# A change to a kernel

A Trainium2 kernel in raw Bass for eight cores. Each change is traced through the code before it is run; then its result is given, and at the end why.

## The inputs

From the reference program:

~~~python
D_MODEL = 1024
BATCH = 4
SEQ = 4096
DEPTH = 1
CHUNK = 64
Q_BLOCK = 128
HEAD_DIM = 64
ROPE_THETA = 10000.0
EPS = 1e-6
N_DIFF_HEADS = 4
DIFF_V_DIM = 2 * HEAD_DIM
DIFF_QK = N_DIFF_HEADS * 2 * HEAD_DIM
DIFF_V = N_DIFF_HEADS * DIFF_V_DIM
N_FOX_HEADS = 8
FOX_W = N_FOX_HEADS * HEAD_DIM
MIX_W = DIFF_V + FOX_W
PROJ_WIDTHS = (DIFF_QK, DIFF_QK, DIFF_V, FOX_W, FOX_W, FOX_W, N_FOX_HEADS)
D_IN = sum(PROJ_WIDTHS)
N_GROUPS = 4
EXPERTS_PER_GROUP = 4
N_EXPERTS = N_GROUPS * EXPERTS_PER_GROUP
TOP_K_IN_GROUP = 2
D_EXPERT = D_MODEL // 2
def setup_inputs(seed: int = 0) -> dict:
    key = jax.random.key(seed)
    ks = jax.random.split(key, 20)
    f32 = jnp.float32
    nrm = lambda k, shape, s: jax.random.normal(k, shape, f32) * s
    gain = lambda k, shape: 1.0 + 0.02 * jax.random.normal(k, shape, f32)
    return {
        "x": jax.random.normal(ks[0], (BATCH, SEQ, D_MODEL), f32),
        "norm_attn_g": gain(ks[1], (DEPTH, D_MODEL)),
        "w_in": nrm(ks[2], (DEPTH, D_MODEL, D_IN), D_MODEL ** -0.5),
        "b_forget": jax.random.uniform(ks[3], (DEPTH, N_FOX_HEADS), f32, 1.0, 4.0),
        "lambda_q1": nrm(ks[4], (DEPTH, HEAD_DIM), 0.1),
        "lambda_k1": nrm(ks[5], (DEPTH, HEAD_DIM), 0.1),
        "lambda_q2": nrm(ks[6], (DEPTH, HEAD_DIM), 0.1),
        "lambda_k2": nrm(ks[7], (DEPTH, HEAD_DIM), 0.1),
        "diff_norm_g": gain(ks[8], (DEPTH, DIFF_V_DIM)),
        "w_out": nrm(ks[9], (DEPTH, MIX_W, D_MODEL), MIX_W ** -0.5),
        "norm_ffn_g": gain(ks[10], (DEPTH, D_MODEL)),
        "router_group_w": nrm(ks[11], (DEPTH, D_MODEL, N_GROUPS), D_MODEL ** -0.5),
        "router_group_b": nrm(ks[12], (DEPTH, N_GROUPS), 0.01),
        "router_expert_w": nrm(ks[13], (DEPTH, D_MODEL, N_EXPERTS), D_MODEL ** -0.5),
        "router_expert_b": nrm(ks[14], (DEPTH, N_EXPERTS), 0.01),
        "w_gate": nrm(ks[15], (DEPTH, N_EXPERTS, D_MODEL, D_EXPERT), D_MODEL ** -0.5),
        "w_up": nrm(ks[16], (DEPTH, N_EXPERTS, D_MODEL, D_EXPERT), D_MODEL ** -0.5),
        "w_down": nrm(ks[17], (DEPTH, N_EXPERTS, D_EXPERT, D_MODEL), D_EXPERT ** -0.5),
        "norm_final_g": gain(ks[18], (D_MODEL,)),
    }
~~~

## The kernel

This version passes the check below. Parts that the changes do not touch are left out, as marked.

~~~python
import numpy as np
import ml_dtypes
from contextlib import ExitStack
import concourse.bass as bass
import concourse.mybir as mybir
from concourse.bass_utils import run_bass_kernel_spmd
F32 = mybir.dt.float32
BF16 = mybir.dt.bfloat16
I32 = mybir.dt.int32
AF = mybir.ActivationFunctionType
ALU = mybir.AluOpType
AX = mybir.AxisListType
EPS = 1e-6
LAM_INIT = 0.8 - 0.6 * 1.0
NEXP = 16
CAP = 512
NSLOT = NEXP * CAP
# ... lines 18 to 23 stand in the diff
    for m in range(4):
        js += ([4 * m, 4 * m + 3] if hf == 0 else [4 * m + 1, 4 * m + 2])
    return js
def other_qtiles(hf):
# ... lines 28 to 31 left out
def own_tile(tk):
    return 8 * (tk // 4) + tk % 4
# ... lines 34 to 48 left out
    last = {st["u"]: g for g, st in enumerate(steps) if st["last"]}
    return units, steps, last
def build():
    nc = bass.Bass("TRN2", target_bir_lowering=False)
    def din(name, shape, dt=F32):
        return nc.dram_tensor(name, list(shape), dt, kind="ExternalInput").ap()
# ... lines 55 to 64 left out
    identf_d = din("identf", [128, 128])
# ... lines 66 to 68 left out
    g_ffn = din("g_ffn", [1, 1024])
# ... lines 70 to 73 left out
    w_out = din("w_out", [1024, 1024])
# ... lines 75 to 78 left out
    wd_d = din("wd", [16, 512, 1024])
    ebase_d = din("ebase", [128, 256])
# ... lines 81 to 86 stand in the diff
        uniq = [0]
        def sb(sc, name, shape, dt):
            uniq[0] += 1
            return sc.enter_context(nc.sbuf_tensor("s%d_%s" % (uniq[0], name), list(shape), dt))
        def sem(sc, name):
            uniq[0] += 1
            return sc.enter_context(nc.semaphore("m%d_%s" % (uniq[0], name)))
        pairs = [es.enter_context(nc.psum_tensor("pair%d" % i, [128, 1024], F32)) for i in range(2)]
        singles = [es.enter_context(nc.psum_tensor("bank%d" % i, [128, 512], F32)) for i in range(4, 8)]
        banks = [pairs[i // 2][:, (i % 2) * 512:(i % 2 + 1) * 512] for i in range(4)] + [b[:, 0:512] for b in singles]
        bcreg = es.enter_context(nc.gpsimd.register("bcreg"))
        br_sp = es.enter_context(nc.sync.register("br_sync"))
        br_act = es.enter_context(nc.scalar.register("br_scalar"))
        br_dve = es.enter_context(nc.vector.register("br_vector"))
        br_pool = es.enter_context(nc.gpsimd.register("br_gpsimd"))
# ... lines 102 to 107 stand in the diff
                last = e.matmul(out=out_ap, lhsT=l, rhs=r, start=(k == 0), stop=(k == n - 1))
            return last
        def w_cols(ap):
            return ap.rearrange("(c p) n -> p c n", p=128)
        def x_rows(n):
            return xb[n * 128:(n + 1) * 128, :]
# ... lines 114 to 117 left out
        def attn_act(e, s, PT):
            for g in range(NS):
# ... lines 120 to 122 left out
                e.activation(out=PT[:, g % RING, :], in_=pairs[g % 2][:, :], func=AF.Exp, scale=0.125).then_inc(s["powered"], 1)
# ... lines 124 to 147 left out
        with ExitStack() as pf:
# ... lines 149 to 170 left out
                    squared = sem(sw, "squared")
                    rooted = sem(sw, "rooted")
                    rs_ok = sem(sw, "rs_ok")
# ... lines 174 to 202 left out
                            def fetch(blk):
                                for n in range(4 * blk, 4 * blk + 4):
                                    if n >= 3:
                                        e.wait_ge(hb_ok, n - 2)
                                    e.dma_start(out=xt[n % 3], in_=x_rows(n)).then_inc(x_in[n % 3], 16)
# ... lines 208 to 378 left out
                    rt = sb(at, "rt", [128, 2], F32)
# ... lines 380 to 387 left out
                        def _(e):
                            e.dma_start(out=maskd[:], in_=maskd_d).then_inc(s["mask_in"], 16)
                            e.dma_start(out=lamt, in_=lam_d.broadcast_to([128, 256])).then_inc(lam_in, 16)
                            e.dma_start(out=gsc[:], in_=dng.broadcast_to([128, 128])).then_inc(gsc_in, 16)
                        @block.gpsimd
                        def _(e):
                            e.memset(zer, 0.0).then_inc(zeroed, 1)
                            e.wait_ge(zeroed, 1)
                            for n in range(NSLOT // 128):
                                e.dma_start(out=xs_d[n * 128:(n + 1) * 128, :], in_=zer).then_inc(xs_clear, 16)
                            e.wait_ge(xs_clear, 16 * (NSLOT // 128))
                        @block.scalar
                        def _(e):
                            e.wait_ge(s["dve_step"], 2)
                            e.activation(out=le[:], in_=ls[:], func=AF.Exp).then_inc(lam_exp, 1)
                            attn_act(e, s, PT)
# ... lines 404 to 406 left out
                            def step(ins):
                                done[0] += 1
                                ins.then_inc(s["dve_step"], 1)
                                e.wait_ge(s["dve_step"], done[0])
# ... lines 411 to 496 left out
                    const_in = sem(fp, "const_in")
# ... lines 498 to 517 left out
                        def _(e):
                            e.dma_start(out=prior[:], in_=prior_d.broadcast_to([128, 64])).then_inc(const_in, 16)
                            e.dma_start(out=tri[:], in_=tri_d).then_inc(const_in, 16)
                            e.dma_start(out=onesf[:], in_=onesf_d).then_inc(const_in, 16)
                        @block.gpsimd
                        def _(e):
                            e.dma_start(out=wK[:], in_=w_cols(w_in[:, 2048:2560])).then_inc(wK_in, 16)
                            e.dma_start(out=wV[:], in_=w_cols(w_in[:, 2560:3072])).then_inc(wV_in, 16)
                            e.dma_start(out=wQ, in_=w_cols(w_in[:, 1536:2048])).then_inc(wQ_in, 16)
# ... lines 527 to 547 left out
                            def step(ins):
                                done[0] += 1
                                ins.then_inc(dve_step, 1)
                                e.wait_ge(dve_step, done[0])
# ... lines 552 to 624 left out
            with ExitStack() as at:
# ... lines 626 to 630 left out
                with nc.Block() as block:
# ... lines 632 to 637 stand in the diff
                    @block.vector
                    def _(e):
                        def weigh(u):
# ... lines 641 to 644 left out
                            e.tensor_tensor(out=Vp[u % 2][:, 0:nk, :].rearrange("p n (z w) -> p n z w", z=2),
                                            in0=V[:, 0:nk, d, :].rearrange("p n (z w) -> p n z w", z=2),
                                            in1=eb[:, i, 0:nk, 2 * d:2 * d + 2].unsqueeze(3).broadcast_to([128, nk, 2, 65]),
                                            op=ALU.mult).then_inc(s["weighted"], 1)
                        def evac(u):
# ... lines 650 to 652 left out
                            e.reciprocal(out=rr[:], in_=ob[:, 64:260:65]).then_inc(s["dve_step"], 1)
                            e.wait_ge(s["dve_step"], u + 1)
                            for z in range(2):
                                for q in range(2):
                                    o0 = (2 * z + q) * 65
                                    last = e.tensor_scalar(out=Otok[:, 2 * i + q, 512 + d * 128 + z * 64:512 + d * 128 + z * 64 + 64],
# ... lines 659 to 675 left out
                    def _(e):
                        def value(g):
# ... lines 678 to 684 left out
                            for k in range(2):
                                for z in range(2):
                                    for q in range(2):
                                        at0 = z * 512 + k * 256 + q * 128
                                        o0 = (2 * z + q) * 65
                                        mm = e.matmul(out=banks[4 + u % 4][:, o0:o0 + 65], lhsT=PT[:, g % RING, at0:at0 + 128],
                                                      rhs=Vp[u % 2][:, st["kb"] + k, z * 65:(z + 1) * 65],
                                                      start=(st["first"] and k == 0 and z == 0 and q == 0),
                                                      stop=(st["last"] and k == 1), skip_group_check=True)
                            mm.then_inc(s["valued"], 1)
                        for g in range(NS + LAG):
                            if g < NS:
                                attn_scores(e, s, KT, QT, g)
                            if g >= LAG:
# ... lines 699 to 708 stand in the diff
            comb = sb(pc, "comb", [128, 16, 16], F32)
# ... lines 710 to 716 stand in the diff
                gbf = sb(c1, "gbf", [128, 1024], F32)
                identf = sb(c1, "identf", [128, 128], F32)
                hm32 = [sb(c1, "hm32%d" % i, [128, 1024], F32) for i in range(2)]
                hmT32 = [sb(c1, "hmT32%d" % i, [128, 8, 128], F32) for i in range(2)]
                Lall = sb(c1, "Lall", [128, 16, 20], F32)
                hmb = sb(c1, "hmb", [128, 16, 1024], BF16)
                def rt(name, shape):
                    return sb(c1, "rt_" + name, shape, F32)
                gmax = rt("gmax", [128, 16])
                gm = rt("gm", [128, 16, 4])
                gd = rt("gd", [128, 16, 4])
                gsum = rt("gsum", [128, 16])
                gw = rt("gw", [128, 16])
# ... lines 730 to 753 stand in the diff
                rooted = sem(c1, "rooted")
                rs_ok = sem(c1, "rs_ok")
# ... lines 756 to 798 stand in the diff
                                keep_o(tk + 1)
                            e.wait_ge(x2_ok, 2 * tk + 2)
# ... lines 801 to 982 stand in the diff
                xgT = [sb(c2, "xgT%d" % i, [128, 8, CAP], BF16) for i in range(2)]
                ysb = [sb(c2, "ysb%d" % i, [128, 1024], F32) for i in range(2)]
# ... lines 985 to 988 left out
                NY = len(ygl)
# ... lines 990 to 1030 left out
                def pe_gate_up(e, s, ex, ft, gq, rhs_of):
# ... lines 1032 to 1038 left out
                    mm_group(e, banks[bu][:], [(wub[b2][:, c, ft * 128:(ft + 1) * 128], rhs_of(c)) for c in range(8)]).then_inc(s["gated"], 1)
# ... lines 1040 to 1044 left out
                def dve_gate(e, s, b2, ft, gq):
                    e.wait_ge(s["silued"], gq + 1)
                    e.wait_ge(s["gated"], 2 * gq + 2)
                    e.tensor_tensor(out=aT[b2][:, ft, :], in0=sg[gq % 2][:], in1=banks[1 if gq % 2 == 0 else 3][:],
                                    op=ALU.mult).then_inc(s["acted"], 1)
                sp = sems_moe("s_")
                xg_in = [sem(c2, "xg_in%d" % i) for i in range(4)]
                xg_turned = sem(c2, "xg_turned")
                xgT_ok = sem(c2, "xgT_ok")
                ys_out = [sem(c2, "ys_out%d" % i) for i in range(2)]
                yg_in = [sem(c2, "yg_in%d" % i) for i in range(NY)]
# ... lines 1056 to 1061 stand in the diff
                def sparse_pool(e):
                    def fetch(ex):
                        for j in range(NJ):
                            q = ex * NJ + j
                            if q >= 4:
                                e.wait_ge(xg_turned, q - 3)
                            e.dma_start(out=xg[q % 4][:], in_=xs_d[q * 128:(q + 1) * 128, :]).then_inc(xg_in[q % 4], 16)
# ... lines 1069 to 1139 left out
                def sparse_pe(e):
                    def turn(ex):
                        for j in range(NJ):
# ... lines 1143 to 1147 left out
                            for c in range(8):
                                last = e.transpose(out=pTv[:, c * 128:(c + 1) * 128], in_=xg[q % 4][:, c * 128:(c + 1) * 128], identity=identb[:])
                            last.then_inc(xg_turned, 1)
                    turn(0)
                    for ex in range(NEXP):
# ... lines 1153 to 1163 left out
                        for j in range(NJ):
                            y = ex * NJ + j
                            for hf in range(2):
                                if y >= 1:
                                    e.wait_ge(sp["y_a"] if hf else sp["y_v"], y)
# ... lines 1169 to 1174 stand in the diff
                    cast_a(e, de, 0, ALL12, 32, 32)
                    for ex in range(NEXP):
                        for tb in range(4):
                            for ft in range(4):
                                act_silu(e, de, (ex * 4 + tb) * 4 + ft)
# ... lines 1180 to 1185 stand in the diff
                            for ft in range(4):
                                gq = (ex * 4 + tb) * 4 + ft
# ... lines 1188 to 1190 left out
                            for tt in range(4):
                                tk = tb * 4 + tt
                                for hf in range(2):
# ... lines 1194 to 1197 left out
                                    e.scalar_tensor_tensor(out=x2[:, tk, hf * 512:(hf + 1) * 512], in0=banks[4 + y % 4][:],
                                                           scalar=comb[:, tk, ex:ex + 1], in1=x2[:, tk, hf * 512:(hf + 1) * 512],
                                                           op0=ALU.mult, op1=ALU.add).then_inc(y_added, 1)
# ... lines 1201 to 1206 stand in the diff
                            if tb == 0:
                                e.wait_ge(de["cast_v"], 6 * ex + 6)
                                e.wait_ge(de["cast_a"], 6 * ex + 6)
                            for ft in range(4):
                                pe_gate_up(e, de, ex, ft, (ex * 4 + tb) * 4 + ft, lambda c: hmT[:, c, tb * 512:(tb + 1) * 512])
# ... lines 1212 to 1219 left out
                with nc.Block() as block:
                    @block.sync
                    def _(e):
                        e.reg_load(br_sp, ovf[0:1, 0:1])
                        with e.If_eq(br_sp, 0):
                            sparse_sp(e)
                            e.nop()
                        with e.Else():
                            dense_sp(e)
                            e.nop()
# ... lines 1230 to 1248 left out
                    def _(e):
                        e.reg_load(br_pool, ovf[0:1, 0:1])
                        with e.If_eq(br_pool, 0):
                            sparse_pool(e)
                            e.nop()
                        with e.Else():
                            e.nop()
# ... lines 1256 to 1268 left out
                squared = sem(c3, "squared")
                rooted = sem(c3, "rooted")
                rs_ok = sem(c3, "rs_ok")
# ... lines 1272 to 1275 left out
                    def _(e):
                        e.dma_start(out=gbn[:], in_=g_fin.broadcast_to([128, 1024])).then_inc(g_in, 16)
                        for tk in range(16):
                            e.wait_ge(ob_ok, tk + 1)
                            e.dma_start(out=out[tk * 128:(tk + 1) * 128, :], in_=ob[tk % 2][:]).then_inc(stored[tk % 2], 16)
                        e.wait_ge(stored[0], 16 * 8)
                        e.wait_ge(stored[1], 16 * 8)
# ... lines 1283 to 1305 left out
    pos = np.arange(4096, dtype=f32)
# ... lines 1307 to 1370 left out
        b, hf = c // 2, c % 2
# ... lines 1372 to 1388 left out
        b, hf = c // 2, c % 2
        out[b, own_tokens(hf)] = res.results[c]["out"]
    return out
~~~

## The check

Each version is built for the chip and then run in the instruction-level simulator with its race detector on. The run must end, and the outputs must be finite and agree with the reference within bounds. A version can fail by a data race, a semaphore race, a deadlock, NaN or inf, wrong values, a read of memory that it has not written, or a refusal by the build. The simulator fills memory that was never written with NaN and refuses most reads of bytes that still belong to an earlier tile. The race detector takes semaphore waits and drains, with what follows from them, as order. Queue order serves between TensorE's matmuls and transposes, except in the row-tile case below; on another engine it does not order a compute instruction's write after an earlier compute instruction's read, whatever the distance. It also counts as data races, when nothing orders them, two engines on one PSUM bank and 32-partition quadrant, reads included; two matmuls from different row tiles of one tiling mode into one bank and quadrant; and two Pool instructions in which different Q7 cores both read or both write the same 16 partitions, the cores being counted from each operand's start partition. A wait on an engine's compute instruction covers its earlier compute instructions. Most reads of SBUF or PSUM bytes last written under another tensor's name are refused, padding included.

## Change 1, to the kernel above

~~~diff
--- before.py
+++ after.py
@@ -18,6 +18,7 @@
 NJ = CAP // 128
 OVF_AT = float(CAP)
 LAG = 3
+SBUF_TOP = 229344
 RING = 8
 def own_qtiles(hf):
     js = []
@@ -81,6 +82,7 @@
     ustrict_d = din("ustrict", [128, 128], BF16)
     onesb_d = din("onesb", [128, 128], BF16)
     xs_d = nc.dram_tensor("xs_scratch", [NSLOT, 1024], BF16).ap()
+    hm_d = nc.dram_tensor("hm_scratch", [2048, 1024], BF16).ap()
     ys_d = nc.dram_tensor("ys_scratch", [NSLOT, 1024], F32).ap()
     out = nc.dram_tensor("out", [2048, 1024], F32, kind="ExternalOutput").ap()
     with ExitStack() as es:
@@ -102,6 +104,8 @@
         br_pe = es.enter_context(nc.tensor.register("br_tensor"))
         identb = sb(es, "identb", [128, 128], BF16)
         Otok = sb(es, "Otok", [128, 16, 1024], BF16)
+        wo = nc.alloc_sbuf_tensor_at("wo_top", [128, 8, 1024], BF16, offset=SBUF_TOP - 16384)
+        wo_in = sem(es, "wo_in")
         def mm_group(e, out_ap, pairs):
             n = len(pairs)
             for k, (l, r) in enumerate(pairs):
@@ -632,6 +636,9 @@
                     @block.sync
                     def _(e):
                         e.dma_start(out=maskf[:], in_=maskf_d).then_inc(s["mask_in"], 16)
+                    @block.gpsimd
+                    def _(e):
+                        e.dma_start(out=wo[:], in_=w_cols(w_out)).then_inc(wo_in, 16)
                     @block.scalar
                     def _(e):
                         attn_act(e, s, PT)
@@ -699,10 +706,6 @@
                                 value(g - LAG)
         with ExitStack() as pc:
             x2 = sb(pc, "x2", [128, 16, 1024], F32)
-            hmT = Otok[:].rearrange("p a b -> p (a b)").rearrange("p (c t) -> p c t", c=8)
-            OTt = [sb(pc, "OTt%d" % i, [128, 8, 128], BF16) for i in range(2)]
-            o_turned = sem(pc, "o_turned")
-            o_kept = sem(pc, "o_kept")
             ovf = sb(pc, "ovf", [128, 1], I32)
             w12 = sb(pc, "w12", [128, 2, 16], F32)
             pos = sb(pc, "pos", [128, 2, 16], I32)
@@ -710,7 +713,7 @@
             junk = sb(pc, "junkc", [128, 1024], BF16)
             ssc = sb(pc, "ssc", [128, 16], F32)
             with ExitStack() as c1:
-                wo = sb(c1, "wo", [128, 8, 1024], BF16)
+                OTt = [sb(c1, "OTt%d" % i, [128, 8, 128], BF16) for i in range(2)]
                 xt = [sb(c1, "xc%d" % i, [128, 1024], F32) for i in range(2)]
                 rw32 = sb(c1, "rw32", [128, 8, 20], F32)
                 rbb = sb(c1, "rbb", [128, 20], F32)
@@ -730,24 +733,22 @@
                 pen = rt("pen", [128, 16, 4])
                 EL = rt("EL", [128, 16, 16])
                 EL2 = rt("EL2", [128, 16, 16])
-                m1 = rt("m1", [128, 16])
-                m2 = rt("m2", [128, 16])
-                oh1 = rt("oh1", [128, 16, 16])
-                oh2 = rt("oh2", [128, 16, 16])
+                m12 = rt("m12", [128, 2, 16])
+                oh = rt("oh", [128, 2, 16, 16])
                 dd = rt("dd", [128, 16])
-                w1 = rt("w1", [128, 16])
-                w2 = rt("w2", [128, 16])
-                slotf = rt("slotf", [128, 16, 16])
-                okf = rt("okf", [128, 16, 16])
-                posf = rt("posf", [128, 2, 16])
+                slotf = rt("slotf", [128, 4, 16])
+                okf = rt("okf", [128, 4, 16])
+                psel = rt("psel", [128, 2, 4, 16])
+                posf = rt("posf", [128, 2, 4])
                 cmax = rt("cmax", [128, 1])
                 Mb = sb(c1, "Mb", [128, 16, 16], BF16)
                 ustrict = sb(c1, "ustrict", [128, 128], BF16)
                 onesb = sb(c1, "onesb", [128, 128], BF16)
                 ebase = sb(c1, "ebase", [128, 16, 16], F32)
-                wo_in = sem(c1, "wo_in")
                 const_in = sem(c1, "const_in")
                 x_in = [sem(c1, "xc_in%d" % i) for i in range(2)]
+                o_turned = sem(c1, "o_turned")
+                o_kept = sem(c1, "o_kept")
                 out_done = sem(c1, "out_done")
                 x2_ok = sem(c1, "x2_ok")
                 squared = sem(c1, "squared")
@@ -756,43 +757,56 @@
                 hm_ok = sem(c1, "hm_ok")
                 hm_turned = sem(c1, "hm_turned")
                 hm_kept = sem(c1, "hm_kept")
-                hmT_ok = sem(c1, "hmT_ok")
                 hmb_ok = sem(c1, "hmb_ok")
+                hm_out = sem(c1, "hm_out")
                 routed = sem(c1, "routed")
-                logit_ok = sem(c1, "logit_ok")
                 rt_step = sem(c1, "rt_step")
                 rt_exp = sem(c1, "rt_exp")
+                diff_ok = sem(c1, "diff_ok")
+                chosen = sem(c1, "chosen")
                 ranked = sem(c1, "ranked")
                 pos_ok = sem(c1, "pos_ok")
                 scattered = sem(c1, "scattered")
-                LG = Lall[:, :, 0:4]
-                LE4 = Lall[:, :, 4:20].rearrange("p t (g e) -> p t g e", g=4)
-                EL4 = EL[:].rearrange("p t (g e) -> p t g e", g=4)
-                STEP_GD, STEP_DD, STEP_MB = 3, 14, 20
-                def bc3(a, n):
-                    return a[:].unsqueeze(2).broadcast_to([128, 16, n])
+                oh1, oh2 = oh[:, 0], oh[:, 1]
+                m1, m2 = m12[:, 0, :], m12[:, 1, :]
+                w1, w2 = w12[:, 0, :], w12[:, 1, :]
                 with nc.Block() as block:
                     @block.sync
                     def _(e):
+                        def fetch(tk):
+                            if tk >= 2:
+                                e.wait_ge(x2_ok, 2 * (tk - 1))
+                            e.dma_start(out=xt[tk % 2][:], in_=x_rows(own_tile(tk))).then_inc(x_in[tk % 2], 16)
+                        fetch(0)
+                        fetch(1)
+                        e.dma_start(out=gbf[:], in_=g_ffn.broadcast_to([128, 1024])).then_inc(const_in, 16)
+                        e.dma_start(out=identf[:], in_=identf_d).then_inc(const_in, 16)
                         e.dma_start(out=rw32[:], in_=w_cols(rw_d)).then_inc(const_in, 16)
                         e.dma_start(out=rbb[:], in_=rb_d.broadcast_to([128, 20])).then_inc(const_in, 16)
-                        e.dma_start(out=gbf[:], in_=g_ffn.broadcast_to([128, 1024])).then_inc(const_in, 16)
-                        e.dma_start(out=identf[:], in_=identf_d).then_inc(const_in, 16)
                         e.dma_start(out=ustrict[:], in_=ustrict_d).then_inc(const_in, 16)
                         e.dma_start(out=onesb[:], in_=onesb_d).then_inc(const_in, 16)
                         e.dma_start(out=ebase[:].rearrange("p a b -> p (a b)"), in_=ebase_d).then_inc(const_in, 16)
                         for tk in range(16):
-                            if tk >= 2:
-                                e.wait_ge(x2_ok, 2 * (tk - 1))
-                            e.dma_start(out=xt[tk % 2][:], in_=x_rows(own_tile(tk))).then_inc(x_in[tk % 2], 16)
+                            if tk + 2 < 16:
+                                fetch(tk + 2)
+                            e.wait_ge(hmb_ok, tk + 1)
+                            e.dma_start(out=hm_d[tk * 128:(tk + 1) * 128, :], in_=hmb[:, tk, :]).then_inc(hm_out, 16)
+                        e.wait_ge(hm_out, 16 * 16)
                     @block.scalar
                     def _(e):
                         def keep_o(tk):
                             e.wait_ge(o_turned, tk + 1)
                             if tk >= 2:
                                 e.wait_ge(out_done, 2 * (tk - 1))
-                            e.activation(out=OTt[tk % 2][:], in_=banks[2 + tk % 2][:].bitcast(BF16).rearrange("p (c t) -> p c t", c=8),
+                            e.activation(out=OTt[tk % 2][:], in_=banks[2].bitcast(BF16).rearrange("p (c t) -> p c t", c=8),
                                          func=AF.Copy).then_inc(o_kept, 1)
+                        def keep_hm(tk):
+                            for k in range(2):
+                                e.wait_ge(hm_turned, 2 * tk + k + 1)
+                                if tk >= 2 and k == 0:
+                                    e.wait_ge(routed, tk - 1)
+                                e.activation(out=hmT32[tk % 2][:, 4 * k:4 * k + 4, :], in_=banks[4 + k].rearrange("p (c t) -> p c t", c=4),
+                                             func=AF.Copy).then_inc(hm_kept, 1)
                         keep_o(0)
                         for tk in range(16):
                             if tk + 1 < 16:
@@ -801,182 +815,174 @@
                             if tk >= 1:
                                 e.wait_ge(squared, tk)
                             e.activation(out=junk[:], in_=x2[:, tk, :], func=AF.Square, accum_out=ssc[:, tk:tk + 1]).then_inc(squared, 1)
-                        e.wait_ge(squared, 16)
-                        e.activation(out=ssc[:], in_=ssc[:], func=AF.Sqrt, scale=1.0 / 1024, bias=EPS).then_inc(rooted, 1)
-                        for tk in range(16):
-                            for k in range(2):
-                                bk = 2 + 2 * (tk % 2) + k
-                                e.wait_ge(hm_turned, 2 * tk + k + 1)
-                                if tk >= 2 and k == 0:
-                                    e.wait_ge(hmT_ok, 2 * (tk - 1))
-                                    e.wait_ge(routed, tk - 1)
-                                e.activation(out=hmT32[tk % 2][:, 4 * k:4 * k + 4, :], in_=banks[bk][:].rearrange("p (c t) -> p c t", c=4),
-                                             func=AF.Copy).then_inc(hm_kept, 1)
-                        e.wait_ge(rt_step, STEP_GD)
+                            e.wait_ge(squared, tk + 1)
+                            e.activation(out=ssc[:, tk:tk + 1], in_=ssc[:, tk:tk + 1], func=AF.Sqrt, scale=1.0 / 1024, bias=EPS).then_inc(rooted, 1)
+                            if tk >= 1:
+                                keep_hm(tk - 1)
+                        keep_hm(15)
+                        e.wait_ge(diff_ok, 2)
                         e.activation(out=gd[:], in_=gd[:], func=AF.Exp).then_inc(rt_exp, 1)
-                        e.wait_ge(rt_step, STEP_DD)
                         e.activation(out=dd[:], in_=dd[:], func=AF.Exp).then_inc(rt_exp, 1)
                     @block.gpsimd
                     def _(e):
-                        e.dma_start(out=wo[:], in_=w_cols(w_out)).then_inc(wo_in, 16)
+                        def scatter(m):
+                            e.wait_ge(pos_ok, m + 1)
+                            e.wait_ge(hmb_ok, 4 * m + 4)
+                            for tk in range(4 * m, 4 * m + 4):
+                                for k in range(2):
+                                    e.indirect_dma_start(out=xs_d[:, :],
+                                                         out_offset=bass.IndirectOffsetOnAxis(ap=pos[:, k, tk:tk + 1], axis=0),
+                                                         in_=hmb[:, tk, :], in_offset=None, bounds_check=bcreg, oob_is_err=False
+                                                         ).then_inc(scattered, 16)
+                        e.reg_mov(bcreg, NSLOT - 1)
                         for tk in range(16):
                             e.wait_ge(hm_ok, tk + 1)
                             e.tensor_copy(out=hmb[:, tk, :], in_=hm32[tk % 2][:]).then_inc(hmb_ok, 1)
-                        e.reg_mov(bcreg, NSLOT - 1)
-                        e.wait_ge(pos_ok, 1)
-                        e.wait_ge(hmb_ok, 16)
-                        for tk in range(16):
-                            for k in range(2):
-                                e.indirect_dma_start(out=xs_d[:, :],
-                                                     out_offset=bass.IndirectOffsetOnAxis(ap=pos[:, k, tk:tk + 1], axis=0),
-                                                     in_=hmb[:, tk, :], in_offset=None, bounds_check=bcreg, oob_is_err=False
-                                                     ).then_inc(scattered, 16)
+                            if tk >= 6 and tk % 4 == 2:
+                                scatter(tk // 4 - 1)
+                        scatter(3)
                         e.wait_ge(scattered, 16 * 32)
                     @block.vector
                     def _(e):
+                        done = [0]
+                        def step(ins):
+                            done[0] += 1
+                            ins.then_inc(rt_step, 1)
+                            e.wait_ge(rt_step, done[0])
+                        def choose(m):
+                            t = slice(4 * m, 4 * m + 4)
+                            e.wait_ge(routed, 4 * m + 4)
+                            step(e.tensor_tensor(out=Lall[:, t, :], in0=banks[6 + m % 2][:, 0:80].rearrange("p (t e) -> p t e", t=4),
+                                                 in1=rbb[:].unsqueeze(1).broadcast_to([128, 4, 20]), op=ALU.add))
+                            step(e.tensor_reduce(out=gmax[:, t], in_=Lall[:, t, 0:4], axis=AX.X, op=ALU.max))
+                            step(e.tensor_tensor(out=gm[:, t, :], in0=Lall[:, t, 0:4],
+                                                 in1=gmax[:, t].unsqueeze(2).broadcast_to([128, 4, 4]), op=ALU.is_equal))
+                            step(e.tensor_scalar(out=pen[:, t, :], in0=gm[:, t, :], scalar1=1.0, scalar2=1e30, op0=ALU.subtract, op1=ALU.mult))
+                            step(e.tensor_tensor(out=EL[:, t, :].rearrange("p t (g e) -> p t g e", g=4),
+                                                 in0=Lall[:, t, 4:20].rearrange("p t (g e) -> p t g e", g=4),
+                                                 in1=pen[:, t, :].unsqueeze(3).broadcast_to([128, 4, 4, 4]), op=ALU.add))
+                            step(e.tensor_reduce(out=m1[:, t], in_=EL[:, t, :], axis=AX.X, op=ALU.max))
+                            step(e.tensor_tensor(out=oh1[:, t, :], in0=EL[:, t, :],
+                                                 in1=m1[:, t].unsqueeze(2).broadcast_to([128, 4, 16]), op=ALU.is_equal))
+                            step(e.scalar_tensor_tensor(out=EL2[:, t, :], in0=oh1[:, t, :], scalar=-1e30, in1=EL[:, t, :],
+                                                        op0=ALU.mult, op1=ALU.add))
+                            step(e.tensor_reduce(out=m2[:, t], in_=EL2[:, t, :], axis=AX.X, op=ALU.max))
+                            step(e.tensor_tensor(out=oh2[:, t, :], in0=EL2[:, t, :],
+                                                 in1=m2[:, t].unsqueeze(2).broadcast_to([128, 4, 16]), op=ALU.is_equal))
+                            e.tensor_tensor(out=Mb[:, t, :], in0=oh1[:, t, :], in1=oh2[:, t, :], op=ALU.add).then_inc(chosen, 1)
+                        def place(m):
+                            t = slice(4 * m, 4 * m + 4)
+                            e.wait_ge(ranked, m + 1)
+                            rank = banks[3][:, 64 * m:64 * m + 64].rearrange("p (a b) -> p a b", a=4)
+                            e.tensor_scalar(out=okf[:], in0=rank, scalar1=float(CAP), scalar2=1.0e6, op0=ALU.is_ge, op1=ALU.mult)
+                            step(e.tensor_tensor(out=slotf[:], in0=rank, in1=ebase[:, t, :], op=ALU.add))
+                            step(e.tensor_tensor(out=slotf[:], in0=slotf[:], in1=okf[:], op=ALU.add))
+                            step(e.tensor_tensor(out=psel[:], in0=oh[:, :, t, :],
+                                                 in1=slotf[:].unsqueeze(1).broadcast_to([128, 2, 4, 16]), op=ALU.mult))
+                            step(e.tensor_reduce(out=posf[:], in_=psel[:], axis=AX.X, op=ALU.add))
+                            e.tensor_copy(out=pos[:, :, t], in_=posf[:]).then_inc(pos_ok, 1)
+                            e.wait_ge(pos_ok, m + 1)
                         for tk in range(16):
                             e.wait_ge(x_in[tk % 2], 16 * (tk // 2 + 1))
                             for hf in range(2):
                                 e.wait_ge(out_done, 2 * tk + hf + 1)
-                                e.tensor_tensor(out=x2[:, tk, hf * 512:(hf + 1) * 512], in0=banks[hf][:],
+                                e.tensor_tensor(out=x2[:, tk, hf * 512:(hf + 1) * 512], in0=banks[hf],
                                                 in1=xt[tk % 2][:, hf * 512:(hf + 1) * 512], op=ALU.add).then_inc(x2_ok, 1)
-                        e.wait_ge(rooted, 1)
-                        e.reciprocal(out=ssc[:], in_=ssc[:]).then_inc(rs_ok, 1)
-                        e.wait_ge(rs_ok, 1)
-                        e.wait_ge(x2_ok, 32)
-                        e.wait_ge(const_in, 16 * 7)
-                        def normed(tk):
+                            if tk == 0:
+                                e.wait_ge(const_in, 16 * 7)
+                            if tk >= 6 and tk % 4 == 2:
+                                choose(tk // 4 - 1)
+                            if tk >= 6 and tk % 4 == 3:
+                                place(tk // 4 - 1)
+                            e.wait_ge(rooted, tk + 1)
+                            e.reciprocal(out=ssc[:, tk:tk + 1], in_=ssc[:, tk:tk + 1]).then_inc(rs_ok, 1)
+                            e.wait_ge(rs_ok, tk + 1)
                             if tk >= 2:
                                 e.wait_ge(hm_turned, 2 * (tk - 1))
                                 e.wait_ge(hmb_ok, tk - 1)
                             e.scalar_tensor_tensor(out=hm32[tk % 2][:], in0=x2[:, tk, :], scalar=ssc[:, tk:tk + 1], in1=gbf[:],
                                                    op0=ALU.mult, op1=ALU.mult).then_inc(hm_ok, 1)
-                        for tk in range(16):
-                            normed(tk)
-                            for k in range(2):
-                                e.wait_ge(hm_kept, 2 * tk + k + 1)
-                                e.tensor_copy(out=hmT[:, 4 * k:4 * k + 4, tk * 128:(tk + 1) * 128],
-                                              in_=hmT32[tk % 2][:, 4 * k:4 * k + 4, :]).then_inc(hmT_ok, 1)
-                            e.wait_ge(routed, tk + 1)
-                            e.tensor_tensor(out=Lall[:, tk, :], in0=banks[6 + tk % 2][:, 0:20], in1=rbb[:], op=ALU.add).then_inc(logit_ok, 1)
-                        e.wait_ge(logit_ok, 16)
-                        e.tensor_reduce(out=gmax[:], in_=LG, axis=AX.X, op=ALU.max).then_inc(rt_step, 1)
-                        e.wait_ge(rt_step, 1)
-                        e.tensor_tensor(out=gm[:], in0=LG, in1=bc3(gmax, 4), op=ALU.is_equal).then_inc(rt_step, 1)
-                        e.wait_ge(rt_step, 2)
-                        e.tensor_tensor(out=gd[:], in0=LG, in1=bc3(gmax, 4), op=ALU.subtract).then_inc(rt_step, 1)
-                        e.wait_ge(rt_exp, 1)
-                        e.tensor_reduce(out=gsum[:], in_=gd[:], axis=AX.X, op=ALU.add).then_inc(rt_step, 1)
-                        e.wait_ge(rt_step, 4)
-                        e.reciprocal(out=gw[:], in_=gsum[:]).then_inc(rt_step, 1)
-                        e.wait_ge(rt_step, 5)
-                        e.tensor_scalar(out=pen[:], in0=gm[:], scalar1=1.0, scalar2=1e30, op0=ALU.subtract, op1=ALU.mult).then_inc(rt_step, 1)
-                        e.wait_ge(rt_step, 6)
-                        e.tensor_tensor(out=EL4, in0=LE4, in1=gm[:].unsqueeze(3).broadcast_to([128, 16, 4, 4]), op=ALU.mult).then_inc(rt_step, 1)
-                        e.wait_ge(rt_step, 7)
-                        e.tensor_tensor(out=EL4, in0=EL4, in1=pen[:].unsqueeze(3).broadcast_to([128, 16, 4, 4]), op=ALU.add).then_inc(rt_step, 1)
-                        e.wait_ge(rt_step, 8)
-                        e.tensor_reduce(out=m1[:], in_=EL[:], axis=AX.X, op=ALU.max).then_inc(rt_step, 1)
-                        e.wait_ge(rt_step, 9)
-                        e.tensor_tensor(out=oh1[:], in0=EL[:], in1=bc3(m1, 16), op=ALU.is_equal).then_inc(rt_step, 1)
-                        e.wait_ge(rt_step, 10)
-                        e.scalar_tensor_tensor(out=EL2[:], in0=oh1[:], scalar=-1e30, in1=EL[:], op0=ALU.mult, op1=ALU.add).then_inc(rt_step, 1)
-                        e.wait_ge(rt_step, 11)
-                        e.tensor_reduce(out=m2[:], in_=EL2[:], axis=AX.X, op=ALU.max).then_inc(rt_step, 1)
-                        e.wait_ge(rt_step, 12)
-                        e.tensor_tensor(out=oh2[:], in0=EL2[:], in1=bc3(m2, 16), op=ALU.is_equal).then_inc(rt_step, 1)
-                        e.wait_ge(rt_step, 13)
-                        e.tensor_tensor(out=dd[:], in0=m2[:], in1=m1[:], op=ALU.subtract).then_inc(rt_step, 1)
+                        choose(3)
+                        place(3)
+                        e.wait_ge(ranked, 5)
+                        step(e.tensor_reduce(out=cmax[:], in_=banks[3][:, 256:272], axis=AX.X, op=ALU.max))
+                        step(e.tensor_scalar(out=ovf[:], in0=cmax[:], scalar1=OVF_AT, scalar2=None, op0=ALU.is_gt))
+                        e.tensor_tensor(out=gd[:], in0=Lall[:, :, 0:4], in1=gmax[:].unsqueeze(2).broadcast_to([128, 16, 4]),
+                                        op=ALU.subtract).then_inc(diff_ok, 1)
+                        e.tensor_tensor(out=dd[:], in0=m2, in1=m1, op=ALU.subtract).then_inc(diff_ok, 1)
                         e.wait_ge(rt_exp, 2)
-                        e.tensor_scalar(out=w1[:], in0=dd[:], scalar1=1.0, scalar2=None, op0=ALU.add).then_inc(rt_step, 1)
-                        e.wait_ge(rt_step, 15)
-                        e.reciprocal(out=w1[:], in_=w1[:]).then_inc(rt_step, 1)
-                        e.wait_ge(rt_step, 16)
-                        e.tensor_tensor(out=w1[:], in0=w1[:], in1=gw[:], op=ALU.mult).then_inc(rt_step, 1)
-                        e.wait_ge(rt_step, 17)
-                        e.tensor_tensor(out=w2[:], in0=dd[:], in1=w1[:], op=ALU.mult).then_inc(rt_step, 1)
-                        e.tensor_copy(out=w12[:, 0, :], in_=w1[:]).then_inc(rt_step, 1)
-                        e.tensor_tensor(out=Mb[:], in0=oh1[:], in1=oh2[:], op=ALU.add).then_inc(rt_step, 1)
-                        e.wait_ge(rt_step, 18)
-                        e.tensor_copy(out=w12[:, 1, :], in_=w2[:]).then_inc(rt_step, 1)
-                        e.wait_ge(ranked, 2)
-                        e.tensor_reduce(out=cmax[:], in_=banks[1][:, 0:16], axis=AX.X, op=ALU.max).then_inc(rt_step, 1)
-                        e.wait_ge(rt_step, 22)
-                        e.tensor_scalar(out=cmax[:], in0=cmax[:], scalar1=OVF_AT, scalar2=None, op0=ALU.is_gt).then_inc(rt_step, 1)
-                        e.wait_ge(rt_step, 23)
-                        e.tensor_copy(out=ovf[:], in_=cmax[:]).then_inc(rt_step, 1)
-                        rank = banks[0][:, 0:256].rearrange("p (a b) -> p a b", a=16)
-                        e.tensor_tensor(out=slotf[:], in0=rank, in1=ebase[:], op=ALU.add).then_inc(rt_step, 1)
-                        e.wait_ge(rt_step, 25)
-                        e.tensor_tensor(out=okf[:], in0=slotf[:], in1=ebase[:], op=ALU.subtract).then_inc(rt_step, 1)
-                        e.wait_ge(rt_step, 26)
-                        e.tensor_scalar(out=okf[:], in0=okf[:], scalar1=float(CAP), scalar2=1.0e6, op0=ALU.is_ge, op1=ALU.mult).then_inc(rt_step, 1)
-                        e.wait_ge(rt_step, 27)
-                        e.tensor_tensor(out=slotf[:], in0=slotf[:], in1=okf[:], op=ALU.add).then_inc(rt_step, 1)
-                        e.wait_ge(rt_step, 28)
-                        e.tensor_tensor(out=okf[:], in0=slotf[:], in1=oh1[:], op=ALU.mult).then_inc(rt_step, 1)
-                        e.wait_ge(rt_step, 29)
-                        e.tensor_reduce(out=posf[:, 0, :], in_=okf[:], axis=AX.X, op=ALU.add).then_inc(rt_step, 1)
-                        e.wait_ge(rt_step, 30)
-                        e.tensor_tensor(out=okf[:], in0=slotf[:], in1=oh2[:], op=ALU.mult).then_inc(rt_step, 1)
-                        e.wait_ge(rt_step, 31)
-                        e.tensor_reduce(out=posf[:, 1, :], in_=okf[:], axis=AX.X, op=ALU.add).then_inc(rt_step, 1)
-                        e.wait_ge(rt_step, 32)
-                        e.tensor_copy(out=pos[:], in_=posf[:]).then_inc(pos_ok, 1)
-                        e.tensor_tensor(out=oh1[:], in0=oh1[:], in1=bc3(w1, 16), op=ALU.mult).then_inc(rt_step, 1)
-                        e.tensor_tensor(out=oh2[:], in0=oh2[:], in1=bc3(w2, 16), op=ALU.mult).then_inc(rt_step, 1)
-                        e.wait_ge(rt_step, 34)
-                        e.tensor_tensor(out=comb[:], in0=oh1[:], in1=oh2[:], op=ALU.add)
+                        step(e.tensor_reduce(out=gsum[:], in_=gd[:], axis=AX.X, op=ALU.add))
+                        step(e.reciprocal(out=gw[:], in_=gsum[:]))
+                        step(e.tensor_scalar(out=w1, in0=dd[:], scalar1=1.0, scalar2=None, op0=ALU.add))
+                        step(e.reciprocal(out=w1, in_=w1))
+                        step(e.tensor_tensor(out=w1, in0=w1, in1=gw[:], op=ALU.mult))
+                        step(e.tensor_tensor(out=w2, in0=dd[:], in1=w1, op=ALU.mult))
+                        step(e.tensor_tensor(out=oh[:], in0=oh[:], in1=w12[:].unsqueeze(3).broadcast_to([128, 2, 16, 16]), op=ALU.mult))
+                        step(e.tensor_tensor(out=comb[:], in0=oh1, in1=oh2, op=ALU.add))
                     @block.tensor
                     def _(e):
                         def turn_o(tk):
-                            if tk >= 2:
-                                e.wait_ge(o_kept, tk - 1)
-                            pTv = banks[2 + tk % 2][:].bitcast(BF16)
+                            if tk >= 1:
+                                e.wait_ge(o_kept, tk)
+                            pTv = banks[2].bitcast(BF16)
                             for c in range(8):
                                 last = e.transpose(out=pTv[:, c * 128:(c + 1) * 128], in_=Otok[:, tk, c * 128:(c + 1) * 128],
                                                    identity=identb[:])
                             last.then_inc(o_turned, 1)
+                        def project(tk):
+                            e.wait_ge(o_kept, tk + 1)
+                            for hf in range(2):
+                                if tk >= 1:
+                                    e.wait_ge(x2_ok, 2 * tk - 1 + hf)
+                                mm_group(e, banks[hf], [(OTt[tk % 2][:, c, :], wo[:, c, hf * 512:(hf + 1) * 512]) for c in range(8)]
+                                         ).then_inc(out_done, 1)
+                        def turn_hm(tk):
+                            e.wait_ge(hm_ok, tk + 1)
+                            for k in range(2):
+                                if tk >= 1:
+                                    e.wait_ge(hm_kept, 2 * (tk - 1) + k + 1)
+                                for c in range(4 * k, 4 * k + 4):
+                                    last = e.transpose(out=banks[4 + k][:, (c % 4) * 128:(c % 4 + 1) * 128],
+                                                       in_=hm32[tk % 2][:, c * 128:(c + 1) * 128], identity=identf[:])
+                                last.then_inc(hm_turned, 1)
+                        def route(tk):
+                            e.wait_ge(hm_kept, 2 * tk + 2)
+                            m = tk // 4
+                            if m >= 2 and tk % 4 == 0:
+                                e.wait_ge(chosen, m - 1)
+                            mm_group(e, banks[6 + m % 2][:, 20 * (tk % 4):20 * (tk % 4) + 20],
+                                     [(hmT32[tk % 2][:, c, :], rw32[:, c, :]) for c in range(8)]).then_inc(routed, 1)
+                        def rank(m):
+                            e.wait_ge(chosen, m + 1)
+                            for tk in range(4 * m, 4 * m + 4):
+                                last = mm_group(e, banks[3][:, tk * 16:(tk + 1) * 16],
+                                                [(onesb[:], Mb[:, tp, :]) for tp in range(tk)] + [(ustrict[:], Mb[:, tk, :])])
+                            last.then_inc(ranked, 1)
                         turn_o(0)
                         e.wait_ge(wo_in, 16)
                         for tk in range(16):
                             if tk + 1 < 16:
                                 turn_o(tk + 1)
-                            e.wait_ge(o_kept, tk + 1)
-                            for hf in range(2):
-                                if tk >= 1:
-                                    e.wait_ge(x2_ok, 2 * tk - 1 + hf)
-                                mm_group(e, banks[hf][:], [(OTt[tk % 2][:, c, :], wo[:, c, hf * 512:(hf + 1) * 512]) for c in range(8)]
-                                         ).then_inc(out_done, 1)
-                        e.wait_ge(const_in, 16 * 7)
-                        for tk in range(16):
-                            e.wait_ge(hm_ok, tk + 1)
-                            if tk == 0:
-                                e.wait_ge(o_kept, 16)
-                            for k in range(2):
-                                bk = 2 + 2 * (tk % 2) + k
-                                if tk >= 2:
-                                    e.wait_ge(hm_kept, 2 * (tk - 2) + k + 1)
-                                for c in range(4 * k, 4 * k + 4):
-                                    last = e.transpose(out=banks[bk][:, (c % 4) * 128:(c % 4 + 1) * 128],
-                                                       in_=hm32[tk % 2][:, c * 128:(c + 1) * 128], identity=identf[:])
-                                last.then_inc(hm_turned, 1)
-                            e.wait_ge(hm_kept, 2 * tk + 2)
+                            project(tk)
+                            if tk == 1:
+                                e.wait_ge(const_in, 16 * 7)
+                            if tk >= 1:
+                                turn_hm(tk - 1)
                             if tk >= 2:
-                                e.wait_ge(logit_ok, tk - 1)
-                            mm_group(e, banks[6 + tk % 2][:, 0:20], [(hmT32[tk % 2][:, c, :], rw32[:, c, :]) for c in range(8)]
-                                     ).then_inc(routed, 1)
-                        e.wait_ge(rt_step, STEP_MB)
-                        for tk in range(16):
-                            last = mm_group(e, banks[0][:, tk * 16:(tk + 1) * 16],
-                                            [(onesb[:], Mb[:, tp, :]) for tp in range(tk)] + [(ustrict[:], Mb[:, tk, :])])
-                        last.then_inc(ranked, 1)
-                        mm_group(e, banks[1][:, 0:16], [(onesb[:], Mb[:, tp, :]) for tp in range(16)]).then_inc(ranked, 1)
+                                route(tk - 2)
+                            if tk >= 6 and tk % 4 == 2:
+                                rank(tk // 4 - 1)
+                        turn_hm(15)
+                        route(14)
+                        route(15)
+                        rank(3)
+                        mm_group(e, banks[3][:, 256:272], [(onesb[:], Mb[:, tp, :]) for tp in range(16)]).then_inc(ranked, 1)
             with ExitStack() as c2:
                 wgb = [sb(c2, "wgb%d" % i, [128, 8, 512], BF16) for i in range(2)]
                 wub = [sb(c2, "wub%d" % i, [128, 8, 512], BF16) for i in range(2)]
                 wdb = [sb(c2, "wdb%d" % i, [128, 4, 1024], BF16) for i in range(2)]
                 stg = [sb(c2, "stg%d" % i, [128, 1024], F32) for i in range(3)]
+                hmT = Otok[:].rearrange("p a b -> p (a b)").rearrange("p (c t) -> p c t", c=8)
                 aT = [sb(c2, "aT%d" % i, [128, 4, 512], BF16) for i in range(2)]
                 sg = [sb(c2, "sg%d" % i, [128, 512], F32) for i in range(2)]
                 xg = [sb(c2, "xg%d" % i, [128, 1024], BF16) for i in range(4)]
@@ -1056,6 +1062,9 @@
                 yg_used = sem(c2, "yg_used")
                 de = sems_moe("d_")
                 y_added = sem(c2, "y_added")
+                dm_in = [sem(c2, "dm_in%d" % i) for i in range(4)]
+                dm_turned = sem(c2, "dm_turned")
+                dm_kept = sem(c2, "dm_kept")
                 def sparse_sp(e):
                     for ex in range(NEXP):
                         sp_weights(e, sp, ex)
@@ -1169,6 +1178,10 @@
                                 mm_group(e, banks[4 + hf][:], [(aT[b2][:, ft, j * 128:(j + 1) * 128], wdb[b2][:, ft, hf * 512:(hf + 1) * 512])
                                                                for ft in range(4)]).then_inc(sp["downed"], 1)
                 def dense_sp(e):
+                    for tk in range(16):
+                        if tk >= 4:
+                            e.wait_ge(dm_turned, tk - 3)
+                        e.dma_start(out=xg[tk % 4][:], in_=hm_d[tk * 128:(tk + 1) * 128, :]).then_inc(dm_in[tk % 4], 16)
                     for ex in range(NEXP):
                         sp_weights(e, de, ex)
                 def dense_act(e):
@@ -1180,6 +1193,10 @@
                             if tb == 0 and ex + 1 < NEXP:
                                 cast_a(e, de, ex + 1, ALL12, 32, 32)
                 def dense_dve(e):
+                    for tk in range(16):
+                        e.wait_ge(dm_turned, tk + 1)
+                        e.tensor_copy(out=hmT[:, :, tk * 128:(tk + 1) * 128],
+                                      in_=banks[6 + tk % 2].bitcast(BF16).rearrange("p (c t) -> p c t", c=8)).then_inc(dm_kept, 1)
                     cast_v(e, de, 0, ALL12, 32, 32)
                     for ex in range(NEXP):
                         for tb in range(4):
@@ -1201,6 +1218,15 @@
                             if tb == 0 and ex + 1 < NEXP:
                                 cast_v(e, de, ex + 1, ALL12, 32, 32)
                 def dense_pe(e):
+                    for tk in range(16):
+                        e.wait_ge(dm_in[tk % 4], 16 * (tk // 4 + 1))
+                        if tk >= 2:
+                            e.wait_ge(dm_kept, tk - 1)
+                        pTv = banks[6 + tk % 2].bitcast(BF16)
+                        for c in range(8):
+                            last = e.transpose(out=pTv[:, c * 128:(c + 1) * 128], in_=xg[tk % 4][:, c * 128:(c + 1) * 128], identity=identb[:])
+                        last.then_inc(dm_turned, 1)
+                    e.wait_ge(dm_kept, 16)
                     for ex in range(NEXP):
                         b2 = ex % 2
                         for tb in range(4):
~~~

### Trace

1. The diff, hunk by hunk.
   - `SBUF_TOP`: a byte constant.
   - `hm_d`: a DRAM scratch of [2048, 1024] BF16.
   - `wo`, at a fixed offset, with `wo_in` in `es`.
   - Fox attention block: a Pool DMA fills `wo`.
   - `pc`: `hmT`, `OTt`, `o_turned` and `o_kept` leave; `OTt` and the semaphores go to `c1`.
   - `c1` tiles: `m12`, `oh`, `psel`; smaller `slotf`, `okf`, `posf`; semaphores `hm_out`, `diff_ok`, `chosen`; `hmT_ok` and `logit_ok` go.
   - `c1` block: one fused loop per engine. Banks 0-1 project, 2 turns O, 3 ranks, 4-5 turn hm, 6-7 route.
   - `c2`: `hmT` as a view of `Otok`; a dense prologue on `xg`, `hm_d` and banks 6-7 with `dm_*`.

2. Space: does `wo` collide with `c1` tiles? `wo` spans 212960 to 229344. `es` tiles printed: 256 + 32768 = 33024. `pc` printed: 65536 + 4 + 128 + 128 + 1024 + 2048 + 64 = 68932. `c1`: large tiles 68048, rt tiles 6308, then `Mb`, `ustrict`, `onesb`, `ebase` 2048. The sum is 178360, about 18 KB under `wo` once the 16 KiB DMA scratch is added. Attention pools are mostly left out, as is the allocator's handling of a fixed offset, so those are not judged. `wo` is read only in `project`, after `e.wait_ge(wo_in, 16)`.

3. Bank 2. `turn_o(tk)` waits `o_kept` >= tk, so ACT has finished reading tile tk-1. `keep_o(tk)` waits `o_turned` >= tk+1, and for `OTt[tk % 2]` waits `out_done` >= 2(tk-1), that is, project(tk-2) done. At tk=2: `o_kept` 2 and `out_done` 2. Ordered.

4. Could the fused loops deadlock? First trips: PE does turn_o(0), turn_o(1) after keep_o(0), project(0). DVE adds and gives `x2_ok` 2; ACT does Square and Sqrt, `rooted` 1; DVE writes hm32[0], `hm_ok` 1. PE trip 1 does project(1), then turn_hm(0), which needs `hm_ok` 1. ACT trip 1 ends in keep_hm(0). PE trip 2 reaches route(0), which needs `hm_kept` 2. All earlier work.
   Trip 6: DVE choose(0) wants `routed` 4, given by route(3) in PE trip 5. PE rank(0) at trip 6 wants `chosen` 1, given by DVE at trip 6 after project(6) alone. DVE place(0) at trip 7 wants `ranked` 1, from PE before project(7). Pool copies tile 6 and then waits for `pos_ok` 1; DVE trip 7 needs only `hmb_ok` 6, already given.
   Tail: place(2) at trip 15 needs `ranked` 3 from PE trip 14. keep_hm(15) needs `routed` 14, from route(13) in PE trip 15. rank(3) wants `chosen` 4, from choose(3) on `routed` 16. No cycle.

5. hm buffers. DVE writes hm32[tk % 2] after `hm_turned` >= 2(tk-1) and `hmb_ok` >= tk-1, so both readers of tile tk-2 are done. hmT32[tk % 2] is rewritten after `routed` >= tk-1, so route(tk-2) is done. Banks 4-5 are rewritten after `hm_kept` of the same half. Closed.

6. Banks 6-7. Groups m=0 and m=2 share bank 6. choose(0) reads it after `routed` 4, while PE's next routes go to bank 7. route(8), m=2, waits `chosen` 1, which comes after choose(0)'s read; route(12) waits `chosen` 2. The four 20-column groups each use start; as the Trainium skill's PSUM page says, that clears bits and not data, so finished logits stay.

7. Bank 3 during the loop. rank(m) is the writer; place(m) reads it twice, in the `okf` and `slotf` instructions. Can rank(m+1) write while place(m) reads? rank(1) waits `chosen` 2, from DVE's choose(1) at trip 10, behind place(0) of trip 7. rank(2) waits `chosen` 3, behind place(1). rank(3) waits `chosen` 4, behind place(2). These reads are covered.

8. Bank 3 at the tail. PE's code is `rank(3)`, then at once `mm_group(e, banks[3][:, 256:272], ...)...then_inc(ranked, 1)`. What stands between them? rank(3)'s last matmul raises `ranked` to 4; the 16 total matmuls follow with no wait in front, and their last raises it to 5.
   DVE's code is `choose(3)`, `place(3)`, then `e.wait_ge(ranked, 5)`. place(3) opens with `e.wait_ge(ranked, m + 1)`, which is 4. So at `ranked` = 4 DVE reads `banks[3][:, 192:256]` for `okf` and again for `slotf`, while PE writes columns 256 to 271 of that bank on all 128 partitions.

9. Does any other edge order them? The only PE wait after choose(3) is rank(3)'s `chosen` 4, which precedes place(3). The `ranked` 5 wait stands after place(3) and covers only the `cmax` read. PE never waits `pos_ok`. Neither order is forced. Disjoint columns do not help: the skill's PSUM page states that a TensorE write and a VectorE read in one bank and 32-partition quadrant collide whatever addresses they touch. The removed code put the total in bank 1 and had DVE wait `ranked` 2 before reading either bank, so that guard left with the rewrite.

10. Remaining places. Scatters read `pos` columns after `pos_ok` m+1 and `hmb` after `hmb_ok` 4m+4. `hm_d` is stored after `hmb_ok` tk+1 and the block waits `hm_out` 256. gd and dd pass to ACT by `diff_ok` 2 and return by `rt_exp` 2. In `place`, `okf`'s reader follows a wait on the later `slotf` step, which covers it. The dense prologue waits `dm_in` before reading `xg`, and `dm_kept` 16 before `hmT` is used.

11. Weighing. The waits terminate, and the semaphores checked have determinate counts. The fault met is bank 3 in the tail: the total matmuls against place(3)'s two reads, unordered in every run, with the PE group issued immediately after the increment that releases the reader. The forecast is a data race reported as a PSUM bank conflict.

Verdict before the run: it fails with a data race (chance of passing: 4 in 100).

### Result

The version failed with a data race.

~~~text
PsumBankConflict: PSUM bank conflict (core 0): DVE READ(pair1) and the earlier PE WRITE(pair1) both use PSUM bank 3, partitions 0-31, and nothing orders them: the earlier instruction is PE instruction #9499 and engine DVE is only synchronized with PE instructions through #9483.
Prior Instruction I-16882 :  PE Matmult out=[dt.float32@pair1_set+768:[[1024, 128], [1, 16]]] in=[dt.bfloat16@s144_Mb_set+240:[[256, 128], [1, 16]], dt.bfloat16@s146_onesb_set:[[128, 128], [1, 128]]] start_tensor_calc=False stop_tensor_calc=True tile_size=(128, 128) tile_position=(0, 0)  update:S[m168_ranked]++1
Current Instruction I-15923 : DVE TensorScalarPtr out=[dt.float32@s140_rt_okf_set:[[64, 128], [1, 64]]] in=[dt.float32@pair1_set+704:[[1024, 128], [1, 64]], 512, 1000000] op0=AluOpType.is_ge reverse0=False op1=AluOpType.mult reverse1=False apply_transpose=False is_tensor_scalar_addr=False is_scalar_tensor_tensor=False is_tensor_tensor_scan=False negate_second_output=False 
~~~

## Trying a fix

Step 8 found this. PE #9499, the last of 16 total matmuls, writes `pair1` at +768; DVE's `okf` instruction reads +704. DVE is synchronized only through #9483, `rank(3)`'s end. PE must wait for `pos_ok` 4, which covers both of `place(3)`'s reads.

~~~diff
--- before.py
+++ after.py
@@ -977,4 +977,5 @@
                         route(15)
                         rank(3)
+                        e.wait_ge(pos_ok, 4)
                         mm_group(e, banks[3][:, 256:272], [(onesb[:], Mb[:, tp, :]) for tp in range(16)]).then_inc(ranked, 1)
             with ExitStack() as c2:
~~~

`place(3)` gives `pos_ok` 4 after both bank 3 reads, and it needs only `ranked` 4, which precedes the new wait. DVE then waits for `ranked` 5, so no cycle forms. No count or space total changes. The other banks' handovers, rechecked, are guarded. What remains is a hidden fault in left-out lines, in the dense prologue or in the placement of `wo`, which this stop could have masked. Chance of passing: 88 in 100.

The patched version passed the check.

The run confirms that the `pos_ok` 4 wait removes the conflict and opens no deadlock in the simulator; no chip run of the patched version is shown. It cures the fault, giving up the overlap of the total matmuls with `place(3)`, including four DVE instructions after its last bank 3 read. "PE must wait for `pos_ok` 4" is too strong: bank 2, free after `keep_o(15)`, could hold the total and its `cmax` read instead.

## Why change 1 failed

The rule, from the message and the Trainium skill's PSUM page: two engines in one bank and quadrant conflict where nothing orders them, whatever the columns. Before the change the total was written to bank 1 and the ranks to bank 0, and `e.wait_ge(ranked, 2)` stood before DVE's reads of either result.

A chip is exposed too: that page measures PSUM_COLLISION and wrong data for a TensorE write overlapping a VectorE read. No chip run is shown.

The trace in hindsight. The forecast was right, by the reported cause. Steps 8 and 9 decided it, and both hold; step 9 also traces the lost guard correctly. Step 2's listed sizes recount to 33024, 68932 and 178360. Step 2 left the attention pools and the allocator's treatment of a fixed offset unjudged, and said so. The patched version keeps the `wo` placement, the fused loops, the bank 6-7 routing and the dense prologue, so the check accepts those that the run executed; which arm of the overflow branch ran is not printed.

To carry over. When a rewrite puts a second PE result into a PSUM bank and quadrant whose first result another engine reads, check that the first result's reader waits for the second result too, or that the second result's matmuls wait for that reader, as rank(1) to rank(3) do through `chosen`.
